# Down projection and final norm of the feed-forward block rewritten as a two-phase seven-product (Winograd) block multiplication

A Trainium2 kernel in Tile, reviewed for correctness before it was run.

## The reference

~~~python
import jax, jax.numpy as jnp
from jax import lax
import numpy as np
D_MODEL = 1024
BATCH = 1
SEQ = 512
DEPTH = 1
D_MIX = D_MODEL
HEAD_DIM = 64
D_RWKV = D_MIX // 2
D_NSA = D_MIX - D_RWKV
RWKV_HEADS = D_RWKV // HEAD_DIM
NSA_Q_HEADS = D_NSA // HEAD_DIM
NSA_KV_HEADS = 2
NSA_GROUP = NSA_Q_HEADS // NSA_KV_HEADS
D_KV = NSA_KV_HEADS * HEAD_DIM
LORA_W = 64
LORA_A = 64
LORA_G = 128
RWKV_SIZES = (D_RWKV, D_RWKV, D_RWKV, LORA_W, LORA_A, LORA_G)
N_RWKV_COLS = sum(RWKV_SIZES)
CMP_BLOCK = 32
CMP_STRIDE = 16
CMP_HIDDEN = 256
SEL_BLOCK = 64
SEL_TOPK = 16
WINDOW = 512
Q_BLOCK = 128
NSA_SIZES = (D_NSA, D_KV, D_KV, D_KV, D_KV, D_KV, D_KV, 3 * NSA_Q_HEADS)
N_NSA_COLS = sum(NSA_SIZES)
N_IN = N_RWKV_COLS + N_NSA_COLS
D_FF = -(-8 * D_MODEL // (3 * 256)) * 256
NORM_EPS = 1e-6
GN_EPS = 64e-5
NEG = -1e30
BIG = 1e30
kernel_name = 'hybrid_rwkv7_nsa_block'
def _split(z, sizes):
    return jnp.split(z, [int(c) for c in np.cumsum(sizes)[:-1]], axis=-1)
def rms_norm(x, g):
    xf = x.astype(jnp.float32)
    y = xf * lax.rsqrt(jnp.mean(xf * xf, axis=-1, keepdims=True) + NORM_EPS)
    return (y * g).astype(x.dtype)
def alibi_slopes(n_heads):
    return 2.0 ** (-8.0 * jnp.arange(1, n_heads + 1, dtype=jnp.float32) / n_heads)
def swiglu(x, w_gate, w_up, w_down):
    return (jax.nn.silu(x @ w_gate) * (x @ w_up)) @ w_down
def rwkv7_time_mix(p, mu, w0, w2, a0, a2, g2, k_k, k_a, r_k, lnx_w, lnx_b):
    B, T, _ = p.shape
    H, N = RWKV_HEADS, HEAD_DIM
    p = p.astype(jnp.float32)
    p_prev = jnp.pad(p, ((0, 0), (1, 0), (0, 0)))[:, :-1]
    p = p + mu * (p_prev - p)
    r, k, v, dw, da, dg = _split(p, RWKV_SIZES)
    w_log = -jax.nn.softplus(-(w0 + jnp.tanh(dw) @ w2)) - 0.5
    decay = jnp.exp(-jnp.exp(w_log))
    a = jax.nn.sigmoid(a0 + da @ a2)
    g = jax.nn.sigmoid(dg) @ g2
    heads = lambda z: z.reshape(B, T, H, N)
    kk = heads(k * k_k)
    kk = kk / jnp.maximum(jnp.sqrt(jnp.sum(kk * kk, axis=-1, keepdims=True)), 1e-12)
    k = k * (1.0 + (a - 1.0) * k_a)
    r, k, v, decay, a = map(heads, (r, k, v, decay, a))
    xs = tuple(jnp.moveaxis(z, 1, 0) for z in (r, decay, k, v, -kk, kk * a))
    def step(S, inp):
        r_t, w_t, k_t, v_t, a_t, b_t = inp
        sa = jnp.einsum('bhvk,bhk->bhv', S, a_t)
        S = S * w_t[:, :, None, :] + sa[..., None] * b_t[:, :, None, :] + v_t[..., None] * k_t[:, :, None, :]
        return S, jnp.einsum('bhvk,bhk->bhv', S, r_t)
    S0 = jnp.zeros((B, H, N, N), jnp.float32)
    _, y = lax.scan(step, S0, xs)
    y = jnp.moveaxis(y, 0, 1)
    mean = jnp.mean(y, axis=-1, keepdims=True)
    var = jnp.mean(jnp.square(y - mean), axis=-1, keepdims=True)
    y = ((y - mean) * lax.rsqrt(var + GN_EPS)).reshape(B, T, D_RWKV) * lnx_w + lnx_b
    bonus = jnp.sum(r * k * r_k, axis=-1, keepdims=True) * v
    return (y + bonus.reshape(B, T, D_RWKV)) * g
def nsa_attention(p, pe_k, pe_v, ck1, ck2, cv1, cv2):
    B, T, _ = p.shape
    Hk, G, dk = NSA_KV_HEADS, NSA_GROUP, HEAD_DIM
    p = p.astype(jnp.float32)
    q, kc, vc, ks, vs, kw, vw, gl = _split(p, NSA_SIZES)
    q = q.reshape(B, T, Hk, G, dk) * (dk ** -0.5)
    gates = jax.nn.sigmoid(gl).reshape(B, T, Hk, G, 3)
    kv_heads = lambda z: z.reshape(B, T, Hk, dk)
    n_cmp = (T - CMP_BLOCK) // CMP_STRIDE + 1
    cmp_idx = np.arange(n_cmp)[:, None] * CMP_STRIDE + np.arange(CMP_BLOCK)[None, :]
    def compress(z, pe, w1, w2):
        blk = kv_heads(z)[:, cmp_idx] + pe[None, None, :, None, :]
        blk = jnp.transpose(blk, (0, 3, 1, 2, 4)).reshape(B, Hk, n_cmp, CMP_BLOCK * dk)
        return jax.nn.gelu(blk @ w1) @ w2
    k_cmp = compress(kc, pe_k, ck1, ck2)
    v_cmp = compress(vc, pe_v, cv1, cv2)
    cmp_start = np.arange(n_cmp) * CMP_STRIDE
    cmp_end = jnp.asarray(cmp_start + CMP_BLOCK - 1)
    n_sel = T // SEL_BLOCK
    top_k = min(SEL_TOPK, n_sel)
    sel_start = np.arange(n_sel) * SEL_BLOCK
    ov = np.clip(np.minimum(cmp_start[:, None] + CMP_BLOCK, sel_start[None, :] + SEL_BLOCK)
                 - np.maximum(cmp_start[:, None], sel_start[None, :]), 0, None) / CMP_STRIDE
    ov = jnp.asarray(ov, jnp.float32)
    k_sel = kv_heads(ks).reshape(B, n_sel, SEL_BLOCK, Hk, dk).transpose(0, 3, 1, 2, 4)
    v_sel = kv_heads(vs).reshape(B, n_sel, SEL_BLOCK, Hk, dk).transpose(0, 3, 1, 2, 4)
    pad = ((0, 0), (WINDOW, 0), (0, 0), (0, 0))
    k_win = jnp.pad(kv_heads(kw), pad)
    v_win = jnp.pad(kv_heads(vw), pad)
    slopes = alibi_slopes(NSA_Q_HEADS).reshape(Hk, G)
    b_ix = jnp.arange(B)[:, None, None, None]
    h_ix = jnp.arange(Hk)[None, :, None, None]
    blk_ids = jnp.arange(n_sel)
    def query_block(qi):
        q0 = qi * Q_BLOCK
        t = q0 + jnp.arange(Q_BLOCK)
        qb = lax.dynamic_slice_in_dim(q, q0, Q_BLOCK, 1)
        gb = lax.dynamic_slice_in_dim(gates, q0, Q_BLOCK, 1)
        s = jnp.einsum('bqhgd,bhcd->bhgqc', qb, k_cmp)
        s = s - slopes[None, :, :, None, None] * jnp.abs(t[:, None] - cmp_end[None, :])
        ok_c = cmp_end[None, :] <= t[:, None]
        p_c = jax.nn.softmax(jnp.where(ok_c, s, NEG), axis=-1) * jnp.any(ok_c, axis=-1)[:, None]
        o_c = jnp.einsum('bhgqc,bhcd->bqhgd', p_c, v_cmp)
        imp = jnp.einsum('bhgqc,cn->bhqn', p_c, ov)
        cur = t // SEL_BLOCK
        valid = blk_ids[None, :] <= cur[:, None]
        forced = (blk_ids[None, :] == 0) | (blk_ids[None, :] == cur[:, None]) | (blk_ids[None, :] == cur[:, None] - 1)
        imp = jnp.where(valid, jnp.where(forced, BIG, imp), NEG)
        top_v, top_i = lax.top_k(imp, top_k)
        kg = k_sel[b_ix, h_ix, top_i]
        vg = v_sel[b_ix, h_ix, top_i]
        pos = top_i[..., None] * SEL_BLOCK + jnp.arange(SEL_BLOCK)
        s = jnp.einsum('bqhgd,bhqnjd->bhgqnj', qb, kg)
        s = s - slopes[None, :, :, None, None, None] * jnp.abs(t[:, None, None] - pos)[:, :, None]
        ok_s = ((top_v > 0.5 * NEG)[..., None] & (pos <= t[:, None, None]))[:, :, None]
        s = jnp.where(ok_s, s, NEG).reshape(B, Hk, G, Q_BLOCK, top_k * SEL_BLOCK)
        p_s = jax.nn.softmax(s, axis=-1)
        o_s = jnp.einsum('bhgqm,bhqmd->bqhgd', p_s, vg.reshape(B, Hk, Q_BLOCK, top_k * SEL_BLOCK, dk))
        kwb = lax.dynamic_slice_in_dim(k_win, q0, Q_BLOCK + WINDOW, 1)
        vwb = lax.dynamic_slice_in_dim(v_win, q0, Q_BLOCK + WINDOW, 1)
        pos_w = q0 - WINDOW + jnp.arange(Q_BLOCK + WINDOW)
        dist = t[:, None] - pos_w[None, :]
        s = jnp.einsum('bqhgd,bkhd->bhgqk', qb, kwb) - slopes[None, :, :, None, None] * jnp.abs(dist)
        ok_w = (pos_w[None, :] >= 0) & (dist >= 0) & (dist < WINDOW)
        p_w = jax.nn.softmax(jnp.where(ok_w, s, NEG), axis=-1)
        o_w = jnp.einsum('bhgqk,bkhd->bqhgd', p_w, vwb)
        return gb[..., 0:1] * o_c + gb[..., 1:2] * o_s + gb[..., 2:3] * o_w
    out = lax.map(query_block, jnp.arange(T // Q_BLOCK))
    return jnp.moveaxis(out, 0, 1).reshape(B, T, D_NSA)
def setup_inputs(seed: int = 0) -> dict:
    key = jax.random.key(seed)
    ks = jax.random.split(key, 26)
    f32 = jnp.float32
    L = DEPTH
    def nrm(k, shape, scale):
        return jax.random.normal(k, shape, f32) * scale
    def gain(k, shape):
        return 1.0 + 0.02 * jax.random.normal(k, shape, f32)
    return {
        'x': nrm(ks[0], (BATCH, SEQ, D_MODEL), 1.0),
        'norm1_g': gain(ks[1], (L, D_MODEL)),
        'w_in': nrm(ks[2], (L, D_MODEL, N_IN), D_MODEL ** -0.5),
        'mu_shift': jax.random.uniform(ks[3], (L, N_RWKV_COLS), f32),
        'rwkv_w0': jax.random.uniform(ks[4], (L, D_RWKV), f32, -4.0, 1.0),
        'rwkv_w2': nrm(ks[5], (L, LORA_W, D_RWKV), 0.1),
        'rwkv_a0': nrm(ks[6], (L, D_RWKV), 0.5),
        'rwkv_a2': nrm(ks[7], (L, LORA_A, D_RWKV), 0.1),
        'rwkv_g2': nrm(ks[8], (L, LORA_G, D_RWKV), LORA_G ** -0.5),
        'rwkv_k_k': 0.85 + 0.05 * jax.random.normal(ks[9], (L, D_RWKV), f32),
        'rwkv_k_a': gain(ks[10], (L, D_RWKV)),
        'rwkv_r_k': nrm(ks[11], (L, RWKV_HEADS, HEAD_DIM), 0.1),
        'rwkv_lnx_w': gain(ks[12], (L, D_RWKV)),
        'rwkv_lnx_b': nrm(ks[13], (L, D_RWKV), 0.01),
        'nsa_pe_k': nrm(ks[14], (L, CMP_BLOCK, HEAD_DIM), 0.1),
        'nsa_pe_v': nrm(ks[15], (L, CMP_BLOCK, HEAD_DIM), 0.1),
        'nsa_cmp_k_w1': nrm(ks[16], (L, CMP_BLOCK * HEAD_DIM, CMP_HIDDEN), (CMP_BLOCK * HEAD_DIM) ** -0.5),
        'nsa_cmp_k_w2': nrm(ks[17], (L, CMP_HIDDEN, HEAD_DIM), CMP_HIDDEN ** -0.5),
        'nsa_cmp_v_w1': nrm(ks[18], (L, CMP_BLOCK * HEAD_DIM, CMP_HIDDEN), (CMP_BLOCK * HEAD_DIM) ** -0.5),
        'nsa_cmp_v_w2': nrm(ks[19], (L, CMP_HIDDEN, HEAD_DIM), CMP_HIDDEN ** -0.5),
        'w_out': nrm(ks[20], (L, D_MIX, D_MODEL), D_MIX ** -0.5),
        'norm2_g': gain(ks[21], (L, D_MODEL)),
        'ffn_w_gate': nrm(ks[22], (L, D_MODEL, D_FF), D_MODEL ** -0.5),
        'ffn_w_up': nrm(ks[23], (L, D_MODEL, D_FF), D_MODEL ** -0.5),
        'ffn_w_down': nrm(ks[24], (L, D_FF, D_MODEL), D_FF ** -0.5),
        'norm_f_g': gain(ks[25], (D_MODEL,)),
    }
def reference(x, norm1_g, w_in, mu_shift, rwkv_w0, rwkv_w2, rwkv_a0, rwkv_a2, rwkv_g2,
              rwkv_k_k, rwkv_k_a, rwkv_r_k, rwkv_lnx_w, rwkv_lnx_b, nsa_pe_k, nsa_pe_v,
              nsa_cmp_k_w1, nsa_cmp_k_w2, nsa_cmp_v_w1, nsa_cmp_v_w2, w_out, norm2_g,
              ffn_w_gate, ffn_w_up, ffn_w_down, norm_f_g):
    h = x
    for i in range(DEPTH):
        u = rms_norm(h, norm1_g[i])
        p_rwkv, p_nsa = jnp.split(u @ w_in[i], [N_RWKV_COLS], axis=-1)
        y_rwkv = rwkv7_time_mix(p_rwkv, mu_shift[i], rwkv_w0[i], rwkv_w2[i], rwkv_a0[i], rwkv_a2[i],
                                rwkv_g2[i], rwkv_k_k[i], rwkv_k_a[i], rwkv_r_k[i],
                                rwkv_lnx_w[i], rwkv_lnx_b[i])
        y_nsa = nsa_attention(p_nsa, nsa_pe_k[i], nsa_pe_v[i], nsa_cmp_k_w1[i], nsa_cmp_k_w2[i],
                              nsa_cmp_v_w1[i], nsa_cmp_v_w2[i])
        y = jnp.concatenate([y_rwkv, y_nsa], axis=-1).astype(h.dtype)
        h = h + y @ w_out[i]
        h = h + swiglu(rms_norm(h, norm2_g[i]), ffn_w_gate[i], ffn_w_up[i], ffn_w_down[i])
    return rms_norm(h, norm_f_g)
_drawn_inputs = setup_inputs
def setup_inputs(seed=0):
    import zlib
    import numpy as np
    out = dict(_drawn_inputs(seed))
    spreads = {}
    factors = {'norm1_g': 3.184,
     'rwkv_k_k': 47.744,
     'rwkv_k_a': 6.244,
     'rwkv_lnx_w': 57.168,
     'rwkv_lnx_b': 200.0,
     'nsa_pe_k': 94.792,
     'norm2_g': 13.542,
     'norm_f_g': 21.96,
     'nsa_pe_v': 41.833}
    for name, (base, spread) in spreads.items():
        noise = np.random.default_rng([zlib.crc32(name.encode()), seed]).standard_normal(out[name].shape)
        drawn = base * np.exp(spread * noise) if base else spread * noise
        out[name] = __import__('jax').numpy.asarray(drawn.astype(out[name].dtype))
    for name, factor in factors.items():
        out[name] = (out[name] * factor).astype(out[name].dtype)
    return out
~~~

## The kernel before

This version passed the check below.

Parts that the change does not touch are left out, as marked.

~~~python
import math
from contextlib import ExitStack
import numpy as np
import heapq
import sys
import concourse.bass as bass
import concourse.tile as tile
from concourse import mybir
from concourse._compat import with_exitstack
F32 = mybir.dt.float32
F32R = mybir.dt.float32r
AF = mybir.ActivationFunctionType
OP = mybir.AluOpType
AX = mybir.AxisListType
GROUP = 880
THR = 3400.0
ANY = {'s2': 24, 's16': 3, 'at': 8, 'mm': 3, 's4': 3}
PORT = 1.0
PACE = 0.8
LAGD = 0.0
COLD = 0.0
ENG = ("PE", "ACT", "DVE", "POOL", "SP")
TABLE = {"Sqrt": 1, "Silu": 2, "Exp": 3, "Tanh": 3}
LAT_OUT = {"PE": 197, "ACT": 145, "DVE": 128, "POOL": 90, "SP": 920}
def free_n(ap):
    n = 1
    for s, c in list(ap.ap)[1:]:
# ... lines 28 to 41 left out
class Rec:
# ... lines 43 to 57 left out
    def cost(self, eng, m, a, k):
# ... lines 59 to 64 left out
        if eng == "PE":
# ... lines 66 to 69 left out
            K, M = l.ap[0][1], free_n(l)
# ... lines 71 to 185 left out
    def deps(self, o, a, k):
# ... lines 187 to 189 left out
        if self.claim is not None:
            name = self.claim.tensor.name
            T = self.t.setdefault(name, dict(t=self.claim.tensor, acc=[], first=o.i, n=0, ops=set()))
            T["ops"].add(o.i)
            if name not in o.tiles: o.tiles.append(name)
        for wr, aps in ((False, ins), (True, outs)):
            for ap in aps:
# ... lines 197 to 202 left out
                T = self.t[name]
                T["ops"].add(o.i)
                keep = []
                for (j, w, a0, a1, mk) in T["acc"]:
                    hit = a0 < q1 and q0 < a1 and (w or wr) and (mk & msk).any() and j != o.i
                    if hit:
                        o.pred[j] = 0
                        if wr and q0 <= a0 and a1 <= q1 and not (mk & ~msk).any():
                            continue
                    keep.append((j, w, a0, a1, mk))
                keep.append((o.i, wr, q0, q1, msk))
                T["acc"] = keep
                if name not in [x for x in o.tiles]:
                    o.tiles.append(name)
    def schedule(self):
        ops = self.ops
# ... lines 219 to 223 left out
        for o in ops:
            for j in o.pred: ops[j].succ.append(o.i)
        pr = [0.0] * len(ops)
        for o in reversed(ops):
            c = o.cost + (2000 if o.eng == "SP" or o.name == "dma_start" else 0)
            pr[o.i] = c + max((pr[s] + (LAT_OUT[o.eng] if ops[s].eng != o.eng or o.eng != "PE" else 0) for s in o.succ), default=0)
        for o in ops: o.prio = pr[o.i] if o.i < self.ordered else -o.i if o.i < self.tail or o.eng == "PE" else pr[o.i] - self.tail - 1e6
        for o in ops[:self.first]: o.prio = 1e12 - o.i
        mid = ops[self.first:self.ordered] + [o for o in ops[self.tail:] if o.eng != "PE"]
        num = {}
        for o in mid: num[o.line[0]] = num.get(o.line[0], 0) + 1
        seen = {}
        for o in mid:
            k = o.line[0]
            n = seen[k] = seen.get(k, -1) + 1
# ... lines 239 to 241 left out
        for name, T in self.t.items():
            t = T["t"]
            left[name] = len(T["ops"])
            b = t.tag_meta.bufs or 1
            g = tags.setdefault(t.tag, dict(bufs=b, fifo=[], free=[(0.0)] * b, ptr=0, id=t.tag))
            g["fifo"].append((T["first"], len(g["fifo"]), name))
        tagof = {}
        tagname = {}
        fifo_i = {}
        for g in tags.values():
            g["fifo"].sort()
            for i, (_, _, n) in enumerate(g["fifo"]):
                tagof[n] = g; fifo_i[n] = i; tagname[n] = self.t[n]["t"].tag.split("_")[0]
        alloced = set()
        tend = {}
        npred = [len(o.pred) for o in ops]
        ready = [0.0] * len(ops)
        cand = {e: set() for e in ENG}
        for o in ops:
# ... lines 261 to 268 left out
        TICK = 10240 / 3
        cnt = {}
        def pe_end(o, s):
# ... lines 272 to 281 left out
            return t
        while len(order) < len(ops):
            best = None
            for e in ENG:
                if not cand[e]: continue
                pick = None
                ef = efree[e]
                lag = False
                if e == "PE":
                    n = int(ef // TICK)
                    cold = cnt.get(n - 1, 0) < THR
                    lag = COLD if cold else LAGD if cnt.get(n, 0) < (ef - n * TICK) * PACE else 0
                for i in cand[e]:
                    o = ops[i]
                    est = ready[i]
                    ok = True
                    ahead = {}
                    for n in o.tiles:
                        if n not in alloced:
# ... lines 301 to 303 left out
                            if fifo_i[n] != g["ptr"] + x:
                                lim = 0 if n.startswith("hold") else ANY.get(tagname[n], 0)
                                if fifo_i[n] - g["ptr"] - x > 3 * lim:
                                    ok = False; break
                                skip = sum(z not in alloced for _, _, z in g["fifo"][g["ptr"]:fifo_i[n]]) - x
                                if skip > lim:
                                    ok = False; break
                            if len(g["free"]) <= x + skip:
                                ok = False; break
                            ahead[g["id"]] = x + 1
                            if x + skip == 0:
# ... lines 315 to 330 left out
                    if lag and o.cols * o.rowf < 1.5 * o.cost:
                        key = (key[0] + lag, key[1], i)
                    if pick is None or key < pick[0]: pick = (key, i, s)
                if pick is None: continue
                if best is None or pick[2] < best[2]: best = (e, pick[1], pick[2])
            if best is None:
                raise RuntimeError("no slot is left for any operation")
            e, i, s = best
            o = ops[i]
# ... lines 340 to 344 left out
            for n in o.tiles:
                if n not in alloced:
                    g = tagof[n]
                    heapq.heappop(g["free"])
                    alloced.add(n)
                    while g["ptr"] < len(g["fifo"]) and g["fifo"][g["ptr"]][2] in alloced: g["ptr"] += 1
            if e == "ACT" and o.table and o.table != table:
                s += 1283; table = o.table
# ... lines 353 to 361 left out
            for n in o.ps: used.setdefault(n, {})[e] = o.end + LAT_OUT[e]
            order.append(i)
            for n in o.tiles:
                left[n] -= 1
# ... lines 366 to 372 left out
                    for x in ops[j].alts or (ops[j].eng,): cand[x].add(j)
        self.order = order
        self.total = max(o.end for o in ops)
        return self.order
    def replay(self):
        for i in self.order:
            o = self.ops[i]
            for f, a, k in o.calls:
                f(*a, **k)
P = 128
T = 512
D = 1024
KD = D // P
DFF = 2816
NF = DFF // P
NH = 8
HD = 64
NHP = 4
C = 64
NC = T // C
NEPS = 1e-6
GEPS = 64e-5
NEG = -1e30
V_G1, V_G2 = 0, 8
V_MU = 16
V_W0, V_A0, V_KK, V_KA, V_RK, V_LW, V_LB = 30, 34, 38, 42, 46, 50, 54
V_PEK, V_PEV = 58, 74
NV = 90
C_ID = 0
C_BO = 128
C_CEN = 256
C_MSK = 384
C_ONE = 512
C_BASE = 640
C_CB = 1152
C_ANY = 1280
C_QSC = 1281
C_NSL = 1285
C_SL = 1293
C_SEL = 1301
C_E = 1333
C_LOW = 1461
NCONST = 1462
NLATE = 4
NPRE = 2
PBAT = (2, 3)
QORDER = (1, 3, 2, 0)
POOL_LO = True
POOL_SC = False
N_X = 16
N_S2 = 47
N_S4 = 5
N_SV = 3
N_RAW = 3
N_SPL = 4
SOLVE_STEP = 4
def PLAN(sol, comp):
    S_, C_ = [sol], [comp]
    return [S_, S_, S_, S_, S_ + C_, S_, S_, S_, C_, C_, C_, C_, C_, C_, C_, C_, [], []]
BIAS = {
    'added': (-10705, 95117, 80685, -25288, -81162),
    'att_cmp': (22831, -34161, 30206, 61306, 52756),
    'att_cmp_t': (33037, -90599, 5234, 174579, -105266),
    'att_s': (32710, -80317, -8968, 47120, -45305),
    'att_v': (15237, -70506, 40313, 63956, -74589),
    'block_kernel': (-168073, -92209, 147611, 66249, -115794),
    'blocks': (-36066, -145255, -115293, 50528, 55012),
    'chain': (370464, -31402, -93722, -8456, -17685),
    'compress': (154993, 85353, 117137, 1151, -116939),
    'finish': (15205, 2102, -34752, -105384, -65015),
    'group_norm': (-82605, -129432, 47889, -82132, 20761),
    'head_spread': (-2715, -68155, 13506, -92231, 178475),
    'head_sums': (-157248, 7848, -94183, 57215, 228935),
    'keys_norm': (33145, 86682, 73450, -73293, 93763),
    'keys_split': (-326909, 32718, -53706, -48444, -215104),
    'lora_split': (-530688, -144609, -112865, -61482, 52370),
    'norm_a': (133265, 237638, -152404, 153237, 119325),
    'norm_b': (170997, -8651, 99781, 72049, -53726),
    'offdiag': (-263516, 42543, -5473, -140348, 94008),
    'out_mm': (-120677, 40810, -43439, 110830, 147621),
    'out_w': (-213276, 10696, 14431, -127408, -36344),
    'parted': (-206671, 64910, -166742, 164291, -169286),
    'prep_a': (59882, 43630, 13242, -158813, -37572),
    'prep_b': (-45834, -11314, 71096, -49158, -62540),
    'proj': (-14460, 48138, -17757, -54508, -89038),
    'proj_plain': (115679, -50637, -13158, -607, 137956),
    'proj_q': (-283665, -79159, 126412, -57513, 15310),
    'proj_tok': (-222476, -51685, -30751, 137870, -22831),
    'shifted': (-48288, 43580, 57700, 90742, -31152),
    'solve': (133355, 60038, -187858, -72581, -104427),
    'stats': (63541, 124401, -38975, -161407, 237179),
    'supply': (42023, 73768, 167198, -75788, 174280),
}
LOOK = {'head_spread': 300, 'norm_a': 300, 'out_w': 60, 'proj_plain': 300, 'parted': 130, 'blocks': 200, 'out_mm': 300, 'group_norm': 60, 'compress': 200, 'att_v': 130, 'keys_split': 300, 'shifted': 60, 'head_sums': 200, 'proj_tok': 130, 'chain': 60, 'solve': 60, 'added': 200, 'finish': 200}
# ... lines 467 to 500 left out
def block_kernel(ctx, tc, xT, xtok, wfm, wtm, vecs, lora, g2w, w1k, w1v, w2k, w2v,
                 wout, wg, wu, wd, gfb, consts, out, dbg=None):
    nc = Rec(tc.nc)
    V, S, G, PE, SY = nc.vector, nc.scalar, nc.gpsimd, nc.tensor, nc.sync
    def mm(o, l, r, start=True, stop=True, glue=False):
        nc.glue = glue
        PE.matmul(o, l, r, start=start, stop=stop)
        nc.glue = False
    def mm3(o, ahi, alo, bhi, blo, first, last):
        mm(o, ahi, bhi, start=first, stop=False)
        mm(o, alo, bhi, start=False, stop=False)
        mm(o, ahi, blo, start=False, stop=last)
    def copy(o, i):
        nc.alt(("ACT", "activation", (o, i, AF.Copy), {}), ("DVE", "tensor_copy", (o, i), {}))
    def scaled(o, i, z):
        nc.alt(("DVE", "tensor_scalar", (o, i, z, None), dict(op0=OP.mult)),
               ("ACT", "activation", (o, i, AF.Copy), dict(scale=z)))
    def plus(o, a, b):
        nc.alt(("DVE", "tensor_tensor", (o, a, b), dict(op=OP.add)),
               ("POOL", "tensor_tensor", (o, a, b), dict(op=OP.add)))
    def minus(o, a, b):
        nc.alt(("DVE", "tensor_tensor", (o, a, b), dict(op=OP.subtract)),
               ("POOL", "tensor_tensor", (o, a, b), dict(op=OP.subtract)))
    def times(o, a, b):
        nc.alt(("DVE", "tensor_tensor", (o, a, b), dict(op=OP.mult)),
               ("POOL", "tensor_tensor", (o, a, b), dict(op=OP.mult)))
    def affine(o, i, a, b):
        f = ((o, i, a, None), dict(op0=OP.mult)) if b is None else ((o, i, a, b), dict(op0=OP.mult, op1=OP.add))
        nc.alt(("POOL", "tensor_scalar") + f, ("DVE", "tensor_scalar") + f)
    def show(name, ap):
        if dbg is not None and name in dbg:
            SY.dma_start(dbg[name], ap)
    def rows(par):
        return slice(par * HD, (par + 1) * HD)
    cp = ctx.enter_context(tc.tile_pool(name="cp", bufs=1))
    wp = ctx.enter_context(tc.tile_pool(name="wp", bufs=1))
    ps = ctx.enter_context(tc.tile_pool(name="ps", bufs=2, space=bass.MemoryType.PSUM))
    ds_ = ctx.enter_context(tc.tile_pool(name="ds", bufs=1, space=bass.MemoryType.DRAM))
    rk = ctx.enter_context(tc.tile_pool(name="rk", bufs=1, side="right"))
    tp = ctx.enter_context(tc.tile_pool(name="tp", bufs=1))
    cst = cp.tile([P, NCONST], F32, name="cst")
    vec = cp.tile([P, NV], F32, name="vec")
    ident = cst[:, C_ID:C_ID + P]
    nscr = ds_.tile([2, C, NHP, NC, C], F32, name="nscr")
    tscr = ds_.tile([2, P, 32, 32], F32, name="tscr")
    def vcol(i):
        return vec[:, i:i + 1]
    def s2(name, shape=(T,), dt=F32):
        return tp.tile([P] + list(shape), dt, name=name, tag="s2", bufs=N_S2)
    def sx(name, shape=(T,), dt=F32):
        return tp.tile([P] + list(shape), dt, name=name, tag="s2", bufs=N_S2)
    def s4(name, shape, dt=F32):
        return tp.tile([P] + list(shape), dt, name=name, tag="s4", bufs=N_S4)
    nbank = [0]
    def bank(tag, bufs):
        nbank[0] += 1
        return ps.tile([P, 512], F32, name=f"b{nbank[0]}", tag=tag, bufs=bufs)
# ... lines 558 to 563 left out
    def load_raw(src, n, name):
        raw = tp.tile([P, n], F32, name=f"{name}w", tag="s2", bufs=N_S2)
        SY.dma_start(raw, src)
        return raw
    def split(raw, n, name, pool=None):
        if pool is None:
            hi = tp.tile([P, n], F32R, name=f"{name}h", tag="s2", bufs=N_S2)
            lo = tp.tile([P, n], F32R, name=f"{name}l", tag="s2", bufs=N_S2)
        else:
            hi, lo = pool(f"{name}h", dt=F32R), pool(f"{name}l", dt=F32R)
        copy(hi, raw)
        minus(lo, raw, hi)
        return hi, lo
    def weights(src, n, name):
        return split(load_raw(src, n, name), n, name)
    SY.dma_start(vec, vecs)
    xrs = [s2(f"xr{k}") for k in range(KD)]
    raw0 = []
    for k in range(KD):
        if k < 2:
            raw0.append(load_raw(wfm[0, :, k * 512:k * 512 + 512], 512, f"wf0{k}"))
        SY.dma_start(xrs[k], xT[:, k, :])
    raw1 = [load_raw(wfm[1, :, k * 512:k * 512 + 512], 512, f"wf1{k}") for k in range(2)]
    SY.dma_start(cst[:, 0:C_BASE], consts[:, 0:C_BASE])
    rt = cp.tile([P, 4], F32, name="rt")
    epst = cp.tile([P, 4], F32, name="epst")
# ... lines 590 to 592 left out
    for k in range(KD):
        xr = xrs[k]
        if k < 2:
            spl0.append(split(raw0[k], 512, f"wf0{k}"))
        hi = sx(f"xhi{k}", dt=F32R)
        lo = sx(f"xlo{k}", dt=F32R)
        S.activation(hi, xr, AF.Copy, scale=vcol(V_G1 + k))
        V.scalar_tensor_tensor(lo, xr, vcol(V_G1 + k), hi, op0=OP.mult, op1=OP.subtract)
        xhi.append(hi)
        xlo.append(lo)
    nc.first = len(nc.ops)
    SY.dma_start(cst[:, C_BASE:NCONST], consts[:, C_BASE:NCONST])
    for k in range(KD):
        xr = xrs[k]
        if k == 0:
            acc = s2("acc")
            S.activation(acc, xr, AF.Square)
        else:
            S.activation(xr, xr, AF.Square)
            plus(acc, acc, xr)
    hrt = cp.tile([P, 4], F32, name="hrt")
    omu = cp.tile([P, 14], F32, name="omu")
    hv = cp.tile([P, 16], F32, name="hv")
# ... lines 616 to 622 left out
    R = s2("R")
# ... lines 624 to 665 left out
    AR = rk.tile([P, NHP, NC, 2, C], F32, name="AR", tag="s16", bufs=4)
    NMQ = [rk.tile([P, NHP, NC, 2 * C], F32, name=f"NMQ{i}", tag="s16", bufs=4) for i in range(2)]
    bk = rk.tile([P, NHP, NC, 2, C], F32, name="bk", tag="s16", bufs=4)
    DC = cp.tile([P, NHP, NC], F32, name="DC")
    msk4 = cst[:, C_MSK:C_MSK + 2 * C].unsqueeze(1).broadcast_to([P, 4, 2 * C])
    er = cp.tile([P, P], F32R, name="er")
# ... lines 672 to 675 left out
    bsum = s2("bsum")
    def head_sums(srcs, name, scale, bias, floor):
        b = brw()
        for hp in range(NHP):
# ... lines 680 to 686 left out
    def parted(v, name):
# ... lines 688 to 691 left out
        return vs
    def head_spread(o, hp, part):
        r = slice(hp * 32, (hp + 1) * 32)
        mm(o, er[r, :], part[r, :])
# ... lines 696 to 759 left out
    def prep_b(hp):
# ... lines 761 to 777 left out
        selr = tp.tile([P, 32], F32, name=f"sr{hp}", tag="sr", bufs=4)
# ... lines 779 to 788 left out
    def solve():
        NS = s4("NS", (32, 32))
        TS = s4("TS", (32, 32))
        TM = s4("TM", (32, 32))
# ... lines 793 to 808 left out
        TT = TM
# ... lines 810 to 849 left out
    def supply(c):
        if c % 2 == 0:
# ... lines 852 to 855 left out
            for z in range(2):
                svs[c + z] = rk.tile([P, 2, NHP, HD], F32, name=f"SV{c + z}", tag="SV", bufs=N_SV)
                copy(svs[c + z][HD:P, 0], ov[rows(z), :, 0, :])
                copy(svs[c + z][0:HD, 1], ov[rows(z), :, 1, :])
        SV = svs.pop(c)
        BK = None
        if c < NC - 1:
            BK = rk.tile([P, NHP, 2, C], F32, name=f"BK{c}", tag="BK", bufs=2)
# ... lines 864 to 877 left out
    def chain():
        Sst = None
        supply(0)
        for c in range(NC):
            SV, BK = feed.pop(c)
            U = rk.tile([P, NHP, HD], F32, name=f"U{c}", tag="U", bufs=2)
# ... lines 884 to 907 left out
            if c < NC - 1:
# ... lines 909 to 913 left out
                Sn = rk.tile([P, NHP, HD], F32, name=f"S{c}", tag="S", bufs=2)
# ... lines 915 to 935 left out
    def group_norm():
        YT = AR[:, :, :, 1, :]
        show("YT", YT)
        Y2 = rk.tile([P, 2, 4, T], F32R, name="Y2", tag="s16", bufs=4)
        gs = rk.tile([P, 2, 4, T], F32, name="gs", tag="s16", bufs=4)
# ... lines 941 to 969 left out
    NT = 280
    QS = {}
    kn, zc, KH, KL = {}, {}, {}, {}
    VT = [s2(f"VT{j}", (2, 256)) for j in range(2)]
    gt = cp.tile([P, 4, NH, 3], F32, name="gt")
    KC = cp.tile([P, 2, 2, 32], F32R, name="KC")
# ... lines 976 to 1025 left out
    def compress():
# ... lines 1027 to 1055 left out
        wv = cp.tile([P, 2, P + HD], F32, name="wv")
# ... lines 1057 to 1066 left out
        VC = s2("VC", (2, 4, HD))
# ... lines 1068 to 1080 left out
    def small(name, bufs, shape=(NH,)):
        return tp.tile([P] + list(shape), F32, name=name, tag=name[:2], bufs=bufs)
# ... lines 1083 to 1112 left out
    def att_s(qt, br):
# ... lines 1114 to 1117 left out
        if qt >= 2 and br == 0:
            pb = rk.tile([P, 2, 4, T], F32, name=f"pb{qt}{br}", tag="s16", bufs=4)
# ... lines 1120 to 1257 left out
    Yn = rk.tile([P, 2, 4, T], F32R, name="Yn", tag="s16", bufs=4)
# ... lines 1259 to 1264 left out
    def out_mm(k, t, half):
        ts_ = slice(t * P, (t + 1) * P)
        hi, lo = wo[k, half]
        mm3(hb_[t][half], yhi[k][:, ts_], ylo[k][:, ts_], hi, lo, k == 0, k == 7)
    def out_w(k):
        for half in range(2):
            raw = load_raw(wout[k, :, half * 512:half * 512 + 512], 512, f"wo{k}{half}")
            wo[k, half] = split(raw, 512, f"wo{k}{half}", s2 if 8 - NLATE <= k < 6 else None)
    for k in range(8 - NLATE):
        out_w(k)
# ... lines 1275 to 1282 left out
    ms2 = cp.tile([P, 4, 2], F32, name="ms2")
    ub = rk.tile([P, 2, 2, 4, 256], F32, name="ub", tag="s16", bufs=4)
    scrs = []
    def norm_a(t):
        scr = [s2(f"scr{t}{half}") for half in range(2)]
        for half in range(2):
            hs = slice(half * 512, half * 512 + 512)
            V.tensor_tensor(h[t][:, hs], hb_[t][half], h[t][:, hs], op=OP.add)
            S.activation(scr[half], h[t][:, hs], AF.Square, accum_out=ms2[:, t, half:half + 1])
        r = ms2[:, t, 0:1]
        V.tensor_tensor(r, r, ms2[:, t, 1:2], op=OP.add)
        S.activation(r, r, AF.Sqrt, bias=epst[:, 0:1], scale=1.0 / D)
        V.reciprocal(r, r)
        for half in range(2):
            V.tensor_scalar(scr[half], h[t][:, half * 512:half * 512 + 512], r, None, op0=OP.mult)
        scrs.append(scr)
    def norm_b(t, banks):
        ts_ = slice(t * P, (t + 1) * P)
        for k4 in range(2):
            o = banks[k4]
# ... lines 1303 to 1305 left out
            for j in range(4):
                S.activation(ub[:, k4, t // 2, j, t % 2 * P:t % 2 * P + P], o[:, j * P:(j + 1) * P], AF.Copy,
                             scale=vcol(V_G2 + k4 * 4 + j))
    nb = {0: ("mm", "rw"), 1: ("mm", "rw"), 2: ("at", "rw"), 3: ("at", "ot")}
    nbufs = {"mm": 2, "rw": 3, "at": 2, "ot": 1}
# ... lines 1311 to 1321 left out
    order = ["mm", "rw", "mm", "rw", "at", "rw", "at", "ot"]
    def fb():
        x = order[fbank[0] % 8]
        fbank[0] += 1
        return bank(x, nbufs[x])
    NP = NF // 2
    xf = {}
    def xsplit(names, blocks, o, q=0):
        for q, (nm, b) in enumerate(zip(names, blocks), q):
            if nm == "b22":
                S.activation(o[:, q, 1], b, AF.Copy, scale=-1.0)
                S.activation(o[:, q, 0], o[:, q, 1].bitcast(F32), AF.Copy, scale=-1.0)
                G.dma_start(o[:, q, 1], b, accum_op=OP.add)
            else:
                S.activation(o[:, q, 0], b, AF.Copy)
                V.tensor_tensor(o[:, q, 1], b, o[:, q, 0], op=OP.subtract)
            xf[nm] = [(o[:, q, 0, j, :], o[:, q, 1, j, :]) for j in range(4)]
    def xtile(name):
        return rk.tile([P, 2, 2, 4, 256], F32R, name=name, tag="s16", bufs=4)
    wf, wraw = {}, {}
    WNAMES = ("wg", "wu")
    def wload(p, z, i, j):
        key = (p, z, i, j)
        if key not in wraw:
            wraw[key] = load_raw((wg, wu)[z][2 * p + i, :, j * 512:j * 512 + 512], 512, f"{WNAMES[z]}{2 * p + i}{j}")
        return wraw[key]
    def wsplit(p, z, nm, raw):
        hi = s2(f"{WNAMES[z]}{p}{nm}h", dt=F32R)
        lo = s2(f"{WNAMES[z]}{p}{nm}l", dt=F32R)
        if nm in ("a12", "a22") or nm == "a11" and 0 < p < NPRE:
            S.activation(lo, raw, AF.Copy, scale=-1.0)
            S.activation(hi, lo.bitcast(F32), AF.Copy, scale=-1.0)
            G.dma_start(lo, raw, accum_op=OP.add)
        else:
            S.activation(hi, raw, AF.Copy)
            V.tensor_tensor(lo, raw, hi, op=OP.subtract)
        wf[p, z, nm] = hi, lo
    sums, sums2 = {}, {}
    def factor(p, nm):
        for z in range(2):
            def w(i, j):
                return wload(p, z, i, j)
            if nm == "a11":
                raw = w(0, 0)
            elif nm == "a12":
                raw = w(0, 1)
            elif nm == "a22":
                raw = w(1, 1)
            elif nm in ("s1", "s2"):
                if (p, z) not in sums:
                    sums[p, z] = s2(f"{WNAMES[z]}s{p}")
                    V.tensor_tensor(sums[p, z], w(1, 0), w(1, 1), op=OP.add)
                raw = sums[p, z]
                if nm == "s2":
                    raw = sums2[p, z] = s2(f"{WNAMES[z]}t{p}")
                    V.tensor_tensor(raw, sums[p, z], w(0, 0), op=OP.subtract)
            elif nm == "s4":
                raw = sums2[p, z]
                V.tensor_tensor(raw, w(0, 1), raw, op=OP.subtract)
            else:
                raw = w(1, 0)
                V.tensor_tensor(raw, w(0, 0), raw, op=OP.subtract)
            wsplit(p, z, nm, raw)
    held, araw = {}, [None] * NF
    big = [None]
    def product(p, nm, x):
        o = fb()
        for z in range(2):
            hi, lo = wf.pop((p, z, nm))
            for j in range(4):
                sl = slice(j * P, (j + 1) * P)
                cs = slice(z * 256, z * 256 + 256)
                f, l = j == 0 and z == 0, j == 3 and z == 1
                xh, xl = xf[x][j]
                mm(o[:, cs], hi[:, sl], xh, start=f, stop=False)
                mm(o[:, cs], lo[:, sl], xh, start=False, stop=False)
                mm(o[:, cs], hi[:, sl], xl, start=False, stop=l)
        return o
    def part(name, tag, bufs):
        return rk.tile([P, 512], F32, name=name, tag=tag, bufs=bufs)
    def plus_bank(c, o, b):
        V.tensor_tensor(c, o, b, op=OP.add)
        return c
    def gated(p, i, l, c):
        f = 2 * p + i
        if araw[f] is None:
            if 2 * NPRE <= f < 2 * NPRE + 8:
                if f == 2 * NPRE:
                    big[0] = rk.tile([P, 8, T], F32, name="acts", tag="s16", bufs=4)
                araw[f] = big[0][:, f - 2 * NPRE, :]
            else:
                araw[f] = s2(f"act{f}")
        o = araw[f][:, l * 256:l * 256 + 256]
        S.activation(o, c[:, 0:256], AF.Silu)
        V.tensor_tensor(o, c[:, 256:512], o, op=OP.mult)
    FORMS = dict(p1=("a11", "b11"), p2=("a12", "b21"), p3=("s4", "b22"), p4=("a22", "t4"),
                 p5=("s1", "t1"), p6=("s2", "t2"), p7=("s3", "t3"))
    def step(p, nm):
        w, x = FORMS[nm]
        factor(p, w)
        o = product(p, w, x)
        if nm == "p1":
            held[p, 1] = part(f"m1{p}", "SV", N_SV)
            S.activation(held[p, 1], o, AF.Copy)
        elif nm == "p6":
            held[p, 6] = plus_bank(held[p, 1] if p < NPRE else part(f"m6{p}", "SV", N_SV), o, held[p, 1])
            if p < NPRE:
                held[p, 5] = plus_bank(part(f"m5{p}", "BK", 2), held[p, 5], held[p, 6])
        elif nm == "p5":
            held[p, 5] = o if p < NPRE else plus_bank(part(f"m5{p}", "BK", 2), o, held[p, 6])
        elif nm == "p2":
            gated(p, 0, 0, plus_bank(part(f"m2{p}", "BK", 2) if p < NPRE else held[p, 1], o, held[p, 1]))
        elif nm == "p7":
            c = plus_bank(s4(f"m7{p}", (512,)), o, held[p, 5])
            plus_bank(held[p, 6], o, held[p, 6])
            gated(p, 1, 1, c)
        elif nm == "p3":
            gated(p, 0, 1, plus_bank(held[p, 5], o, held[p, 5]))
        else:
            gated(p, 1, 0, plus_bank(held[p, 6], o, held[p, 6]))
    nc.ordered = len(nc.ops)
    x1 = xtile("x1")
    xsplit(("b11", "b21"), (ub[:, 0, 0], ub[:, 1, 0]), x1)
    for p in range(NPRE):
        step(p, "p1")
        step(p, "p2")
    b11, b12, b21, b22 = ub[:, 0, 0], ub[:, 0, 1], ub[:, 1, 0], ub[:, 1, 1]
    x2 = xtile("x2")
    V.tensor_tensor(b11, b12, b11, op=OP.subtract)
    xsplit(("t1",), (b11,), x2)
    for p in range(NPRE):
        step(p, "p5")
    V.tensor_tensor(b11, b22, b11, op=OP.subtract)
    xsplit(("t2",), (b11,), x2, 1)
    x3 = xtile("x3")
    V.tensor_tensor(b12, b22, b12, op=OP.subtract)
    xsplit(("t3", "b22"), (b12, b22), x3)
    V.tensor_tensor(b21, b21, b11, op=OP.subtract)
    x4h = [s2(f"x4h{q}", (2, 256), F32R) for q in range(2)]
    x4l = [s2(f"x4l{q}", (2, 256), F32R) for q in range(2)]
    for q in range(2):
        S.activation(x4l[q], b21[:, 2 * q:2 * q + 2, :], AF.Copy, scale=-1.0)
        S.activation(x4h[q], x4l[q].bitcast(F32), AF.Copy, scale=-1.0)
        G.dma_start(x4l[q], b21[:, 2 * q:2 * q + 2, :], accum_op=OP.add)
    xf["t4"] = [(x4h[j // 2][:, j % 2, :], x4l[j // 2][:, j % 2, :]) for j in range(4)]
    for p in range(NPRE):
        step(p, "p6")
    for p in range(NPRE):
        for nm in ("p7", "p3", "p4"):
            step(p, nm)
    for p in range(NPRE, NP):
        for nm in ("p1", "p6", "p5", "p2", "p7", "p3", "p4"):
            step(p, nm)
    last = araw[NF - 1]
    acth, actl = [None] * NF, [None] * NF
    def asplit(f):
        if 3 <= f < 19:
            if (f - 3) % 4 == 0:
                big[0] = rk.tile([P, 2, 4, T], F32R, name=f"act{f}p", tag="s16", bufs=4)
            acth[f], actl[f] = big[0][:, 0, (f - 3) % 4, :], big[0][:, 1, (f - 3) % 4, :]
        else:
            acth[f], actl[f] = s2(f"ah{f}", dt=F32R), s2(f"al{f}", dt=F32R)
        S.activation(acth[f], araw[f], AF.Copy)
        V.tensor_tensor(actl[f], araw[f], acth[f], op=OP.subtract)
    gfs = [s2(f"gfs{half}") for half in range(2)]
    for half in range(2):
        SY.dma_start(gfs[half], gfb[:, half * 512:half * 512 + 512])
    ms3 = cp.tile([P, 4, 3], F32, name="ms3")
    rs3 = cp.tile([P, 4], F32, name="rs3")
    S.activation(rs3, last[:, 0:4], AF.Sqrt, bias=epst[:, 0:1], scale=0.0)
    def down(o, f, t, w, cs=slice(0, 512)):
        ts_ = slice(t * P, (t + 1) * P)
        mm3(o[:, cs], acth[f][:, ts_], actl[f][:, ts_], w[0][:, cs], w[1][:, cs], f == 0, f == NF - 1)
    def added(o, t, half, piece, cs):
        hs = h[t][:, half * 512 + cs.start:half * 512 + cs.stop]
        V.tensor_tensor(hs, o[:, cs], hs, op=OP.add)
        sq = s2(f"fs{half}{t}{piece}")
        S.activation(sq[:, cs], hs, AF.Square, accum_out=ms3[:, t, half + piece:half + piece + 1])
        if half == 0 or t == 3:
            times(hs, hs, gfs[half][:, cs])
    def finish(t):
        r = rs3[:, t:t + 1]
        V.tensor_tensor(r, ms3[:, t, 0:1], ms3[:, t, 1:2], op=OP.add)
        if t == 3:
            V.tensor_tensor(r, r, ms3[:, t, 2:3], op=OP.add)
        S.activation(r, r, AF.Sqrt, bias=epst[:, 0:1], scale=1.0 / D)
        V.reciprocal(r, r)
        a, b = h[t][:, 0:512], h[t][:, 512:1024]
        S.activation(a, a, AF.Copy, scale=r)
        if t == 3:
            V.tensor_scalar(b, b, r, None, op0=OP.mult)
        else:
            V.scalar_tensor_tensor(b, b, r, gfs[1], op0=OP.mult, op1=OP.mult)
        SY.dma_start(out[:, t, 0:512], a)
        SY.dma_start(out[:, t, 512:1024], b)
    FL = NF - 4
    full = slice(0, 512)
    for half in range(2):
        obs = [[(fb(), full)] for _ in range(4 - half)]
        if half:
            obs.append([(fb(), slice(z * 256, z * 256 + 256)) for z in range(2)])
        wdl = [None] * NF
        for f in range(NF):
            if half == 0:
                asplit(f)
            wdl[f] = weights(wd[half, f], 512, f"wd{half}{f}")
            if f < FL:
                for t in range(4):
                    for o, cs in obs[t]:
                        down(o, f, t, wdl[f], cs)
        if half:
            nc.tail = len(nc.ops)
        for t in range(4):
            for z, (o, cs) in enumerate(obs[t]):
                for f in range(FL, NF):
                    down(o, f, t, wdl[f], cs)
                added(o, t, half, z, cs)
            if half:
                finish(t)
    nc.look = LOOK
    for k, v in BIAS.items():
        nc.bias[k] = v[0]
        for q in range(4):
            nc.bias[k, q] = v[q + 1]
    nc.schedule()
    with tc.manual_schedule():
        nc.replay()
def pack(a):
    f = {k: np.asarray(v) for k, v in a.items()}
    x = f['x'][0]
    r = {}
    r['xT'] = x.T.reshape(KD, P, T).transpose(1, 0, 2)
    r['xtok'] = x.reshape(4, P, D).transpose(1, 0, 2)
    w = f['w_in'][0]
    cols = []
    for hp in range(4):
        cols.append(np.arange(512 + hp * P, 512 + (hp + 1) * P))
    cols.append(np.arange(1536, 1664))
    cols.append(np.arange(1664, 1792))
    for hp in range(4):
        cols.append(np.arange(hp * P, (hp + 1) * P))
        cols.append(np.arange(1024 + hp * P, 1024 + (hp + 1) * P))
    mucols = list(cols)
    q0 = 1792
    for g in range(4):
        cols.append(np.concatenate([np.arange(q0 + g * 64, q0 + g * 64 + 64),
                                    np.arange(q0 + (4 + g) * 64, q0 + (4 + g) * 64 + 64)]))
    b = q0 + 512
    kc, vc, ks, vs, kw, vw, gl = (b, b + 128, b + 256, b + 384, b + 512, b + 640, b + 768)
    for s in (ks, kw, kc, vc):
        cols.append(np.arange(s, s + 128))
    def tiles(m):
        return m.reshape(KD, P, -1).transpose(1, 0, 2).reshape(P, -1)
    r['wfm'] = np.stack([tiles(w[:, c]) for c in cols])
    ct = np.concatenate([np.arange(vs, vs + 128), np.arange(vw, vw + 128), np.arange(gl, gl + 24)])
    r['wtm'] = tiles(w[:, ct])
    def pc(v):
        return v.reshape(-1, P).T
    mu = f['mu_shift'][0]
    pes = [f[k][0].reshape(16, P).T for k in ('nsa_pe_k', 'nsa_pe_v')]
    r['vecs'] = np.concatenate(
        [pc(f['norm1_g'][0]), pc(f['norm2_g'][0]), np.stack([mu[c] for c in mucols], 1)]
        + [pc(f[k][0].reshape(-1)) for k in ('rwkv_w0', 'rwkv_a0', 'rwkv_k_k', 'rwkv_k_a', 'rwkv_r_k',
                                             'rwkv_lnx_w', 'rwkv_lnx_b')] + pes, 1)
# ... lines 1586 to 1594 left out
    for g in range(4):
        rows.append(np.concatenate([np.arange(512 + g * 64, 576 + g * 64), np.arange(512 + (4 + g) * 64, 576 + (4 + g) * 64)]))
    r['wout'] = np.stack([wo[q] for q in rows])
    for n, k in (('wg', 'ffn_w_gate'), ('wu', 'ffn_w_up')):
        m = f[k][0].reshape(KD, P, NF, P)
        r[n] = m.transpose(2, 1, 0, 3).reshape(NF, P, D)
    r['wd'] = f['ffn_w_down'][0].reshape(NF, P, 2, 512).transpose(2, 0, 1, 3)
    r['gfb'] = np.broadcast_to(f['norm_f_g'][None, :], (P, D))
    r['consts'] = make_consts()
    return {k: np.ascontiguousarray(v) for k, v in r.items()}
_ORDER = ['xT', 'xtok', 'wfm', 'wtm', 'vecs', 'lora', 'g2w', 'w1k', 'w1v', 'w2k', 'w2v', 'wout', 'wg', 'wu', 'wd',
          'gfb', 'consts']
def kernel(**inputs):
# ... lines 1608 to 1610 left out
    from concourse.bass_utils import run_bass_kernel_spmd as _run
    nc = _bacc.Bacc("TRN2", target_bir_lowering=False, num_devices=1)
    packed = pack(inputs)
    arrays, args = {}, []
    for name in _ORDER:
        a = packed[name]
        arrays[f"in_{name}_dram"] = a
        args.append(nc.dram_tensor(f"in_{name}_dram", a.shape, _mybir.dt.from_np(a.dtype), kind="ExternalInput").ap())
    o = nc.dram_tensor("out_0_dram", (P, 4, D), F32, kind="ExternalOutput").ap()
    args.append(o)
    with _tile.TileContext(nc) as tc:
        block_kernel(tc, *args)
# ... lines 1623 to 1626 left out
~~~

## The change

The down projection so far ran eight plain block products per pair of feed-forward tiles. The new code takes the first nine pairs (`NSEV = 9`) with Winograd's seven products and keeps the last four tiles plain. Phase 0 accumulates the first, fifth and sixth products and the plain lower-right remainder in eight PSUM banks. Phase 1 reuses those banks for the other four products, while the phase 0 sums are folded into the residual `h` before the final norm.

~~~diff
--- before.py
+++ after.py
@@ -414,8 +414,9 @@
 C_LOW = 1461
 NCONST = 1462
 NLATE = 4
 NPRE = 2
+NSEV = 9
 PBAT = (2, 3)
 QORDER = (1, 3, 2, 0)
 POOL_LO = True
 POOL_SC = False
@@ -1472,39 +1473,24 @@
     for p in range(NPRE, NP):
         for nm in ("p1", "p6", "p5", "p2", "p7", "p3", "p4"):
             step(p, nm)
     last = araw[NF - 1]
-    acth, actl = [None] * NF, [None] * NF
-    def asplit(f):
-        if 3 <= f < 19:
-            if (f - 3) % 4 == 0:
-                big[0] = rk.tile([P, 2, 4, T], F32R, name=f"act{f}p", tag="s16", bufs=4)
-            acth[f], actl[f] = big[0][:, 0, (f - 3) % 4, :], big[0][:, 1, (f - 3) % 4, :]
-        else:
-            acth[f], actl[f] = s2(f"ah{f}", dt=F32R), s2(f"al{f}", dt=F32R)
-        S.activation(acth[f], araw[f], AF.Copy)
-        V.tensor_tensor(actl[f], araw[f], acth[f], op=OP.subtract)
     gfs = [s2(f"gfs{half}") for half in range(2)]
     for half in range(2):
         SY.dma_start(gfs[half], gfb[:, half * 512:half * 512 + 512])
     ms3 = cp.tile([P, 4, 3], F32, name="ms3")
     rs3 = cp.tile([P, 4], F32, name="rs3")
     S.activation(rs3, last[:, 0:4], AF.Sqrt, bias=epst[:, 0:1], scale=0.0)
-    def down(o, f, t, w, cs=slice(0, 512)):
-        ts_ = slice(t * P, (t + 1) * P)
-        mm3(o[:, cs], acth[f][:, ts_], actl[f][:, ts_], w[0][:, cs], w[1][:, cs], f == 0, f == NF - 1)
-    def added(o, t, half, piece, cs):
-        hs = h[t][:, half * 512 + cs.start:half * 512 + cs.stop]
-        V.tensor_tensor(hs, o[:, cs], hs, op=OP.add)
-        sq = s2(f"fs{half}{t}{piece}")
-        S.activation(sq[:, cs], hs, AF.Square, accum_out=ms3[:, t, half + piece:half + piece + 1])
+    def added(o, t, half):
+        hs = h[t][:, half * 512:half * 512 + 512]
+        V.tensor_tensor(hs, o, hs, op=OP.add)
+        sq = s2(f"fs{half}{t}")
+        S.activation(sq, hs, AF.Square, accum_out=ms3[:, t, half:half + 1])
         if half == 0 or t == 3:
-            times(hs, hs, gfs[half][:, cs])
+            V.tensor_tensor(hs, hs, gfs[half], op=OP.mult)
     def finish(t):
         r = rs3[:, t:t + 1]
         V.tensor_tensor(r, ms3[:, t, 0:1], ms3[:, t, 1:2], op=OP.add)
-        if t == 3:
-            V.tensor_tensor(r, r, ms3[:, t, 2:3], op=OP.add)
         S.activation(r, r, AF.Sqrt, bias=epst[:, 0:1], scale=1.0 / D)
         V.reciprocal(r, r)
         a, b = h[t][:, 0:512], h[t][:, 512:1024]
         S.activation(a, a, AF.Copy, scale=r)
@@ -1513,32 +1499,120 @@
         else:
             V.scalar_tensor_tensor(b, b, r, gfs[1], op0=OP.mult, op1=OP.mult)
         SY.dma_start(out[:, t, 0:512], a)
         SY.dma_start(out[:, t, 512:1024], b)
-    FL = NF - 4
-    full = slice(0, 512)
-    for half in range(2):
-        obs = [[(fb(), full)] for _ in range(4 - half)]
-        if half:
-            obs.append([(fb(), slice(z * 256, z * 256 + 256)) for z in range(2)])
-        wdl = [None] * NF
-        for f in range(NF):
-            if half == 0:
-                asplit(f)
-            wdl[f] = weights(wd[half, f], 512, f"wd{half}{f}")
-            if f < FL:
-                for t in range(4):
-                    for o, cs in obs[t]:
-                        down(o, f, t, wdl[f], cs)
-        if half:
-            nc.tail = len(nc.ops)
-        for t in range(4):
-            for z, (o, cs) in enumerate(obs[t]):
-                for f in range(FL, NF):
-                    down(o, f, t, wdl[f], cs)
-                added(o, t, half, z, cs)
-            if half:
-                finish(t)
+    ring = rk.tile([P, 8, T], F32R, name="ring", tag="s16", bufs=4)
+    rings = [0]
+    def slot():
+        rings[0] += 1
+        return ring[:, rings[0] % 8, :]
+    def asplit(o, raw, lo=None):
+        if lo is None:
+            n = free_n(raw)
+            o, lo = o[:, 0:n], o[:, n:2 * n]
+        S.activation(o, raw, AF.Copy)
+        V.tensor_tensor(lo, raw, o, op=OP.subtract)
+        return o, lo
+    def bsplit(nm, raw, dma):
+        hi, lo = s2(nm + "h", dt=F32R), s2(nm + "l", dt=F32R)
+        if dma:
+            S.activation(lo, raw, AF.Copy, scale=-1.0)
+            S.activation(hi, lo.bitcast(F32), AF.Copy, scale=-1.0)
+            G.dma_start(lo, raw, accum_op=OP.add)
+        else:
+            S.activation(hi, raw, AF.Copy)
+            V.tensor_tensor(lo, raw, hi, op=OP.subtract)
+        return hi, lo
+    def wdraw(ph, f, half):
+        return load_raw(wd[half, f], 512, f"wd{ph}{f}{half}")
+    def into(os, a, b, first, last):
+        for t in range(2):
+            ts_ = slice(t * P, (t + 1) * P)
+            mm3(os[t], a[0][:, ts_], a[1][:, ts_], b[0], b[1], first, last)
+    def half_of(a, i):
+        return [z[:, i * 256:i * 256 + 256] for z in a]
+    mid = rk.tile([P, 8, T], F32, name="mid", tag="s16", bufs=4)
+    ms = {}
+    cact = rk.tile([P, 2, 4, T], F32R, name="cact", tag="s16", bufs=4)
+    t2s, ca, cw = {}, {}, {}
+    o1, o6, o5, o22 = ([fb() for _ in range(2)] for _ in range(4))
+    for p in range(NSEV):
+        a11, a21, a22 = araw[2 * p][:, 0:256], araw[2 * p][:, 256:512], araw[2 * p + 1][:, 256:512]
+        b11, b12, b22 = wdraw(0, 2 * p, 0), wdraw(0, 2 * p, 1), wdraw(0, 2 * p + 1, 1)
+        e = p == 0, p == NSEV - 1
+        into(o1, asplit(slot(), a11), bsplit(f"wb11{p}", b11, True), *e)
+        m = ms[p] = mid[:, p, :] if p < 8 else s2(f"mid{p}")
+        V.tensor_tensor(m[:, 0:256], a21, a22, op=OP.add)
+        V.tensor_tensor(b12, b12, b11, op=OP.subtract)
+        V.tensor_tensor(m[:, 256:512], m[:, 0:256], a11, op=OP.subtract)
+        am = asplit(slot(), m, slot())
+        into(o5, half_of(am, 0), bsplit(f"wt1{p}", b12, False), *e)
+        V.tensor_tensor(b22, b22, b12, op=OP.subtract)
+        into(o6, half_of(am, 1), bsplit(f"wt2{p}", b22, False), *e)
+        t2s[p] = b22
+    for f in range(2 * NSEV, NF):
+        z = f - 2 * NSEV
+        ca[f] = asplit(cact[:, 0, z, :], araw[f], cact[:, 1, z, :])
+        cw[f, 1] = bsplit(f"wc{f}1", wdraw(0, f, 1), False)
+        into(o22, half_of(ca[f], 1), cw[f, 1], z == 0, f == NF - 1)
+    sums = []
+    for t in range(2):
+        c = part(f"c1{t}", "SV", N_SV)
+        S.activation(c, o1[t], AF.Copy)
+        sums.append(c)
+    later = []
+    def onto(t, half, c):
+        hs = h[t][:, half * 512:half * 512 + 512]
+        later.append(lambda: V.tensor_tensor(hs, c, hs, op=OP.add))
+    o7 = [fb() for _ in range(2)]
+    for p in range(NSEV):
+        a11, a21, a12 = araw[2 * p][:, 0:256], araw[2 * p][:, 256:512], araw[2 * p + 1][:, 0:256]
+        b12, b22, b21 = wdraw(1, 2 * p, 1), wdraw(1, 2 * p + 1, 1), wdraw(1, 2 * p + 1, 0)
+        V.tensor_tensor(ms[p][:, 0:256], a11, a21, op=OP.subtract)
+        V.tensor_tensor(ms[p][:, 256:512], a12, ms[p][:, 256:512], op=OP.subtract)
+        V.tensor_tensor(b12, b22, b12, op=OP.subtract)
+        am = asplit(slot(), ms[p], slot())
+        f7 = half_of(am, 0), bsplit(f"wt3{p}", b12, False)
+        f3 = half_of(am, 1), bsplit(f"wb22{p}", b22, True)
+        if p == 0:
+            us = [plus_bank(part(f"cu{t}", "BK", 2), o6[t], sums[t]) for t in range(2)]
+            o3 = [fb() for _ in range(2)]
+        a2 = asplit(slot(), araw[2 * p + 1], slot())
+        f2 = half_of(a2, 0), bsplit(f"wb21{p}", b21, True)
+        if p == 0:
+            ws = [plus_bank(s2(f"cw{t}"), o5[t], us[t]) for t in range(2)]
+            o2 = [fb() for _ in range(2)]
+        V.tensor_tensor(t2s[p], b21, t2s[p], op=OP.subtract)
+        f4 = half_of(a2, 1), bsplit(f"wt4{p}", t2s[p], False)
+        if p == 0:
+            for t in range(2):
+                plus_bank(h[2 + t][:, 512:1024], o22[t], h[2 + t][:, 512:1024])
+                for i, half, c in ((t, 0, sums[t]), (2 + t, 0, us[t]), (t, 1, ws[t]), (2 + t, 1, ws[t])):
+                    onto(i, half, c)
+            o4 = [fb() for _ in range(2)]
+        e = p == 0, False
+        into(o7, *f7, p == 0, p == NSEV - 1)
+        into(o3, *f3, *e)
+        into(o2, *f2, *e)
+        into(o4, *f4, *e)
+        if p:
+            for _ in range(2):
+                if later:
+                    later.pop(0)()
+    for f in range(2 * NSEV, NF):
+        cw[f, 0] = bsplit(f"wc{f}0", wdraw(1, f, 0), False)
+    nc.tail = len(nc.ops)
+    for t in range(2):
+        hs = h[2 + t][:, 0:512]
+        V.tensor_tensor(hs, o7[t], hs, op=OP.add)
+        added(o7[t], 2 + t, 1)
+    for t in range(4):
+        for half, o in ((0, o2[t]), (1, o3[t])) if t < 2 else ((0, o4[t - 2]),):
+            for f in range(2 * NSEV, NF):
+                ts_ = slice(t * P, (t + 1) * P)
+                mm3(o, ca[f][0][:, ts_], ca[f][1][:, ts_], cw[f, half][0], cw[f, half][1], False, f == NF - 1)
+            added(o, t, half)
+        finish(t)
     nc.look = LOOK
     for k, v in BIAS.items():
         nc.bias[k] = v[0]
         for q in range(4):
~~~

## The check

The check is the build for the chip, then a run in the instruction-level simulator with its race detector on. The run must end, and the outputs must be finite and agree with the reference within bounds. The ways it can end:

A. it passes
B. a data race: two accesses to the same memory (SBUF, PSUM or DRAM) that nothing orders, a PSUM bank conflict among them
C. a semaphore race: a wait that different increments can meet, or an increment or clear that is not ordered with a wait and can change what the wait sees
D. deadlock or hang: instructions wait on each other for ever, whether the build finds the cycle, the simulator stops, or the run times out
E. NaN or inf turns up in an output or on the way
F. wrong values: finite, but they differ from the reference by more than the check allows
G. a read of memory that was never written or still holds another tile's data, or an access out of bounds
H. the build refuses the kernel: no space, an operand or instruction that the hardware rules do not allow, or a check of the builder such as low-precision accumulation
I. the chip stops the program with an error

## The review, before the run

**Algebra.** A is tokens by feed-forward, split at token 256, and B is `wd` split by column half.
- Phase 0 forms S1 = A21+A22, S2 = S1−A11, T1 = B12−B11 and T2 = B22−T1.
- Phase 1 forms S3 = A11−A21, S4 = A12−S2 and T3 = B22−B12 from freshly loaded weights, and T4 = B21−T2.
- `us` is P1+P6 and `ws` is `us`+P5.
- C11 gets `sums`+o2, C12 gets `ws`+o3, C21 gets `us`+o7+o4, and C22 gets `ws`+o7+o22. With T4 = B21−T2 the plus sign on o4 is right.
- Tiles 18 to 21 reach all four quadrants: `o22` in phase 0, and o2, o3 and o4 in the tail with `cw[f, half]`.

**Deferred adds.** `later` receives 8 entries at p = 0. Two are popped per trip from p = 1, so it is empty after p = 4, before the tail. `onto` binds `hs` and `c` as its own locals, so the lambdas do not share a loop variable.

**PSUM.**
- o1, o6, o5 and o22 take eight consecutive `fb()` banks: mm 2, rw 3, at 2, ot 1, each within `nbufs`.
- Before the first matmul into o7, the code copies out o1 and adds out o6, o5 and o22. All eight banks are therefore releasable in program order.
- Each group has one start: `p == 0`, or `z == 0` for o22. o2, o3 and o4 pass False for `last` in the loop and close at `f == NF - 1`.
- No two groups share a bank, so no start clears another group's written-bits.

**Slots.**
- s16 (4): `acts`, `ring`, `mid` and `cact` are live together, exactly four. `x1`, `x2` and `x3` have their last reads in the `step` calls of the final pair, before the first ring write.
- s2 (47): the peak is at phase 1, p = 0. It holds 10 `araw` (0–3 and 12–17), 9 `t2s`, 8 `cw`, 1 `mid8`, 2 `gfs`, 2 `ws`, 3 raw weights and 8 split halves, 43 in all. Phase 0 stays near 35.
- SV holds 2 of 3, and BK 2 of 2.
- The scheduler admits a later tile only if `len(g["free"])` exceeds `x + skip`, so skipped tiles keep a reserve. A program order that fits should not reach "no slot is left".

**Ring reuse.** Phase 0 uses 3 slots a trip and phase 1 uses 4, out of 8. All slots are regions of one tile, and `deps` compares partition ranges and masks, so `schedule` places a rewrite behind the matmuls that read the slot, and Tile adds the wait. A 256-wide source fills both halves of its slot. Wide sources fill two whole slots. No unwritten bytes are read.

**In-place weights.** The accumulating DMA reads b11, b22 and b21 as `raw`. None of them is overwritten afterwards; the later subtractions write b12 or `t2s[p]`. In `bsplit`, `lo` is written, read for `hi`, then accumulated into, the same sequence as the existing `wsplit`.

**Names.** `sums` is rebound from a dict to a list, but `factor` is not called again. The new `asplit` is defined after the old one is removed. The visible tile names do not collide: `wd{ph}{f}{half}` has a one-digit phase and half.

**Final norm.**
- `ms3[:, t, 0]` and `ms3[:, t, 1]` are written once for every t before `finish(t)`; the third column is no longer read.
- For t = 2, half 1 is left unscaled and `finish` applies `gfs[1]`. For t = 3 it is scaled in `added`, and `finish` only multiplies by r.

**Operands.** Vector instructions take at most one PSUM input, and all start at partition 0. Whole tiles as right-hand operands already occur in `out_mm`.

**Numerics.** The combined factors hold up to four terms, which raises rounding error a few times. The hi/lo three-product scheme is kept, and the gate and up products already use the same factorisation with it.

**Least trusted place.** The s2 budget at the start of phase 1 has only four slots to spare, and some allocations are in omitted lines. The extra rounding of the Winograd sums comes next.

Chances: A 86%, B 1%, C 1%, D 3%, E 1%, F 4%, G 1%, H 2%, I 1%.

Forecast: A.

## The result

The version passed the check. It also gave the right result on a Trainium2 chip.

## Which parts matter

Each of these was run through the same check:

- the change without its part at lines 1476 to 1485 (from `acth, actl = [None] * NF, [None] * NF`) of the kernel before: passed the check

## Why

The result shows that the version passes and that it was right on a Trainium2 chip. The places below explain why. Apart from the run with one part left out, each slip named here is reasoned from code and was not run.

**Bank handover.**
- Phase 0 takes eight banks with `o1, o6, o5, o22 = ([fb() for _ in range(2)] for _ in range(4))`. One cycle of `order` is eight banks, so phase 1 needs the same ones back.
- The readouts depend only on phase 0 data: `S.activation(c, o1[t], AF.Copy)`, the `plus_bank` calls for `us` and `ws`, and the add of `o22[t]` into `h`. They also stand before `into(o7, ...)`.
- A readout made to depend on a phase 1 product, when no other bank of that product's tag can come free, would leave `schedule` nothing to pick, and it would raise "no slot is left for any operation".

**Start flags.**
- Each of o1, o6, o5, o7, o2, o3 and o4 starts only at `p == 0`, and o22 only at `z == 0`. Each has its own bank per token tile.
- The tail passes `False` as first, so tiles 18 to 21 add onto the nine pairs. On the chip, a `True` there would clear the bank's written-bits and drop those nine pairs. The Trainium skill, in "PSUM — Partial Sum Buffer", says such a mistake gives wrong numbers and no error.

**Signs.**
- `t2s[p]` is B22−T1 when phase 0 ends. Phase 1 turns it into B21−T2, the negative of the usual fourth factor.
- The tail therefore adds o4 into C21. Swapping the operands of that subtraction while still adding would make C21 wrong and leave the other three quadrants right.

**Partial sums.**
- `us` is P1+P6 and `ws` is `us`+P5. Eight deferred adds are queued at p = 0 and popped two per trip, so the list empties at p = 4 of trips 0 to 8.
- `onto` keeps `hs` and `c` per call. A lambda written directly in the loop would have seen the loop's last values.

**Slots.**
- Counted in code order from the printed lines, with every tile of the trip taken as live at once, tag s2 needs at most 43 of 47 at the start of phase 1. That is 10 `araw`, 9 `t2s`, 8 `cw`, 1 `mid8`, 2 `gfs`, 2 `ws`, 3 raw weights and 8 split halves.
- The test `len(g["free"]) <= x + skip` keeps a slot back for every skipped tile, so by the printed lines running ahead does not take one that code order needs.
- Tag s16 holds exactly `acts`, `ring`, `mid` and `cact`. A fifth long-lived tile there would not fit.

**Ring and in-place work.**
- `slot()` hands out regions of one tile. `deps` adds an edge where partition ranges and masks overlap and one access writes, so `schedule` places a rewrite behind the matmuls that read the region, and Tile adds the wait.
- The accumulating DMAs read b11, b22 and b21. The later subtractions write b12 or `t2s[p]`.

**Norm.** Half 1 of t = 3 is multiplied by `gfs[1]` in `added`, and `finish` then applies only r. The other tiles get `gfs[1]` in `finish`. If the two `t == 3` tests disagreed, the gain would be applied twice or not at all.

**The run with a part left out.** Keeping the old `acth`, `actl` and `asplit` also passes. The new `asplit` rebinds the name before any call, so the old lines do nothing. This run shows only that their removal is harmless.

**Not settled.** No number is shown for the numeric margin, for speed, or for how near the scheduler came to running out of slots. Whether a different `NSEV` would fit was not run.

## On a chip

The result states that the version was also right on a Trainium2 chip, so simulator and chip agree for that run. It does not say how many runs or input draws were made, nor how much of the error bound the seven-product sums use. On this nothing is shown.

## The review in hindsight

The forecast was right. The deciding steps were the bank handover ("All eight banks are therefore releasable in program order"), the start flags, and the s2 count of 43 of 47. Each came with numbers or a line of code, and the tiles the count lists can be recounted from the printed code, though s2 tiles in omitted lines cannot.

The sign of the fourth product was closed by working out T4 = B21−T2, the same form that the gate and up products use.

The note that the new `asplit` stands after the old one is removed fits the run with that part kept: the deletion is inert.

One small flaw is that "Phase 0 stays near 35" was given without its addends. The figure bears out, at about 34 in the last pair: 14 `araw`, 2 `gfs`, 9 `t2s`, `mid8`, two other raw weights and 6 split halves.

## What to carry to other kernels

When a matmul is refactored into fewer products over two phases, work out every output quadrant with the signs the code really stores, remainder tiles included. Then list each PSUM bank with its one start and the readout that must come before its reuse, since the PSUM page says a stray start gives wrong numbers and no error. Count the live tiles of every shared tag at the phase boundary, where tiles kept for the second phase and fresh operands meet.
